# Two-layer conditioned transformer backbone with feed-forward, attention, gating and convolution branches

A Trainium2 kernel in Tile, and a series of changes to it. Each change is traced through the code, then its result is given.

The kernel keeps the 512-token activations resident in SBUF as `X` and streams most weights through `raw` tiles; outside `ada_steps` each is split into a high and a low `F32R` part so that `mm3` forms a near-fp32 product from three matmuls. PSUM is divided into 3 `mm`, 4 `ax` and 1 `st` slots of one bank each. The function `first` overlaps the first modulation vectors, the opening RMS norm and three feed-forward column pairs, with its instructions up to the end of its loop pinned to program order. It is called by the first `ffn`; each of the two layers runs `ffn`, `mix` and `ffn`, while generators in `pend` interleave norms and attention units with the matmuls and `convolve` does the same with the convolution taps. Semaphores and slot releases are generated from the recorded reads and writes of each tile.

## The inputs

The reference program's inputs, by name, type and shape:

~~~text
x: float32 [1, 256, 1024]
c: float32 [1, 1024]
ctx: float32 [1, 256, 1024]
c_ctx: float32 [1024]
w_ada: float32 [2, 1024, 9216]
b_ada: float32 [2, 9216]
norm_g: float32 [2, 3, 1024]
ffn1_w1: float32 [2, 1024, 2816]
ffn1_w3: float32 [2, 1024, 2816]
ffn1_w2: float32 [2, 2816, 1024]
ffn2_w1: float32 [2, 1024, 2816]
ffn2_w3: float32 [2, 1024, 2816]
ffn2_w2: float32 [2, 2816, 1024]
w_in: float32 [2, 1024, 7424]
conv_a_w: float32 [2, 3, 256]
w_a_out: float32 [2, 256, 1024]
sgu_w: float32 [2, 4, 128, 128]
sgu_b: float32 [2, 4, 128]
w_b_out: float32 [2, 256, 1024]
lam_p: float32 [2, 4, 64]
subln_g: float32 [2, 128]
w_c_out: float32 [2, 512, 1024]
conf_dw: float32 [2, 31, 256]
conf_db: float32 [2, 256]
conf_ln_g: float32 [2, 256]
conf_ln_b: float32 [2, 256]
w_d_out: float32 [2, 256, 1024]
w_o: float32 [2, 1024, 1024]
final_g: float32 [1024]
~~~

## The kernel

This version passes the check below.

~~~python
import itertools
from contextlib import ExitStack
import numpy as np
import concourse.bass as bass
import concourse.tile as tile
from concourse import mybir
from concourse._compat import with_exitstack
from concourse.masks import make_identity
F32 = mybir.dt.float32
F32R = mybir.dt.float32r
BF16 = mybir.dt.bfloat16
I32 = mybir.dt.int32
AF = mybir.ActivationFunctionType
ALU = mybir.AluOpType
PSUM = bass.MemoryType.PSUM
P = 128
D = 1024
KD = D // P
SEQ = 256
T = 2 * SEQ
DEPTH = 2
D_FF = 2816
KF = D_FF // P
CW = 256
CONF_K = 31
PAD = CONF_K // 2
HEADS = 4
EPS = 1e-6
NRAW, NW, NA = 6, 3, 36
NMM, NT2 = 3, 5
AHEAD, KEEP_LATE, ADA_LATE = 33, 200, 100
BACK, FRONT = 4, 3
JOIN = 2
HK = 3
DLAG = 2
LOADS = 2
ADA_FROM = 3
CONV = {1: 10, 2: 12}
SUBS = ((0, 8), (8, 16), (16, 22))
GC = float(np.sqrt(2.0 / np.pi))
LAM_INIT = [0.8 - 0.6 * float(np.exp(-0.3 * l)) for l in range(DEPTH)]
X_ = slice(0, SEQ)
C_ = slice(SEQ, T)
ALL = slice(0, T)
def f32(ap):
    return ap.bitcast(F32)
@with_exitstack
def backbone(ctx: ExitStack, tc: tile.TileContext, a: dict, out: bass.AP):
    nc = tc.nc
    pin = [False]
    class Engine:
        def __init__(self, e):
            self.e = e
        def __getattr__(self, name):
            f = getattr(self.e, name)
            if not pin[0]:
                return f
            def g(*x, **y):
                return tc.keep_in_program_order(f(*x, **y))
            return g
    V, S, G, PE, SP = (Engine(e) for e in (nc.vector, nc.scalar, nc.gpsimd, nc.tensor, nc.sync))
    cst = ctx.enter_context(tc.tile_pool(name="cst", bufs=1))
    act = ctx.enter_context(tc.tile_pool(name="act", bufs=1))
    wts = ctx.enter_context(tc.tile_pool(name="wts", bufs=1))
    tmp = ctx.enter_context(tc.tile_pool(name="tmp", bufs=1))
    sml = ctx.enter_context(tc.tile_pool(name="sml", bufs=1))
    psm = ctx.enter_context(tc.tile_pool(name="psm", bufs=NMM, space=PSUM))
    psx = ctx.enter_context(tc.tile_pool(name="psx", bufs=7 - NMM, space=PSUM))
    pst = ctx.enter_context(tc.tile_pool(name="pst", bufs=1, space=PSUM))
    n_ = [0]
    def nm(s):
        n_[0] += 1
        return f"{s}_{n_[0]}"
    def T2(dt=F32, tag="t2", bufs=NT2):
        return tmp.tile([P, T] if dt is not BF16 else [P, 2, T], dt, tag=tag, bufs=bufs, name=nm(tag))
    def A2(dt=F32R):
        return act.tile([P, T], dt, tag="a2", bufs=NA, name=nm("a2"))
    def HL(n):
        if 2 * n > T:
            return A2(), A2()
        t = A2()
        return t[:, :n], t[:, n:2 * n]
    def small(shape, dt=F32, tag="s", bufs=4):
        return sml.tile(shape, dt, tag=tag, bufs=bufs, name=nm(tag))
    def pmm():
        return psm.tile([P, T], F32, tag="mm", name=nm("mm"))
    def pax():
        return psx.tile([P, T], F32, tag="ax", name=nm("ax"))
    def pstat():
        return pst.tile([P, T], F32, tag="st", name=nm("st"))
    mhalf = cst.tile([P, 4], F32, name="mhalf")
    G.memset(mhalf, -0.5)
    s32 = cst.tile([P, KD, 32], F32, name="s32")
    G.memset(s32, 0.0)
    ident = cst.tile([P, P], F32, name="ident")
    make_identity(nc, ident)
    ones = cst.tile([P, 1], F32, name="ones")
    G.memset(ones, 1.0)
    cs = cst.tile([P, KD, 2], F32, name="cs")
    SP.dma_start(cs, a["cs"])
    X = [act.tile([P, T], F32, tag="X", bufs=KD, name=f"X{k}") for k in range(KD)]
    for k in range(KD):
        SP.dma_start(X[k], a["xT"][k])
    def cload(name, shape):
        t = cst.tile(shape, F32, name=f"c_{name}")
        G.dma_start(t, a[name])
        return t
    b_ada = cload("b_ada", [P, DEPTH, 72, 2])
    norm_g = cload("norm_g", [P, DEPTH, 3, KD, 2])
    final_g = cload("final_g", [P, KD])
    rope = cload("rope", [P, 2, SEQ])
    conv_a = cload("conv_a", [P, DEPTH, 2, 3])
    conf_dw = cload("conf_dw", [P, DEPTH, 2, CONF_K])
    conf_v = cload("conf_v", [P, DEPTH, 3, 2])
    subln = cload("subln", [P, DEPTH])
    th = small([P, KD, 2], tag="sc")
    S.activation(th, cs, AF.Tanh, scale=0.5)
    V.tensor_scalar(th, th, 0.5, 0.5, ALU.mult, ALU.add)
    V.tensor_tensor(s32[:, :, 0:2], th, cs, ALU.mult)
    s_b = cst.tile([P, 2, D], F32, name="s_b")
    def silu_b():
        SP.dma_start(s_b, a["cs_b"])
        for s in range(2):
            for o in range(0, D, T):
                th = T2()
                S.activation(th, s_b[:, s, o:o + T], AF.Tanh, scale=0.5)
                V.tensor_scalar(th, th, 0.5, 0.5, ALU.mult, ALU.add)
                V.tensor_tensor(s_b[:, s, o:o + T], th, s_b[:, s, o:o + T], ALU.mult)
    nlam = cst.tile([P, DEPTH], F32, name="nlam")
    sg = cst.tile([P, DEPTH], F32, name="sg")
    def constants():
        pin[0] = True
        lam_p = T2().rearrange("p (l i d) -> p l i d", l=DEPTH, i=4)
        G.dma_start(lam_p, a["lam_p"])
        lt = T2()[:, :DEPTH * 128].rearrange("p (l i d) -> p l i d", l=DEPTH, i=2)
        V.tensor_tensor(lt, lam_p[:, :, 0::2, :], lam_p[:, :, 1::2, :], ALU.mult)
        ls = small([P, DEPTH, 2], tag="ls", bufs=1)
        V.tensor_reduce(ls, lt, mybir.AxisListType.X, ALU.add)
        S.activation(ls, ls, AF.Exp)
        V.tensor_tensor(nlam, ls[:, :, 1], ls[:, :, 0], ALU.subtract)
        for l in range(DEPTH):
            V.tensor_scalar(nlam[:, l:l + 1], nlam[:, l:l + 1], -LAM_INIT[l], None, ALU.add)
            V.tensor_scalar(sg[:, l:l + 1], subln[:, l:l + 1], 1 - LAM_INIT[l], None, ALU.mult)
        pin[0] = False
    mods = [cst.tile([P, 72, 2], F32, name=f"mod{l}") for l in range(DEPTH)]
    nrm_a = [[cst.tile([P, KD, 2], F32, name=f"na{l}{i}") for i in range(3)] for l in range(DEPTH)]
    nrm_b = lambda l, i: mods[l][:, 3 * i * KD:(3 * i + 1) * KD, :]
    gate = [[cst.tile([P, KD, 2], F32, name=f"gt{l}{i}") for i in range(3)] for l in range(DEPTH)]
    def raw_load(src, n, ahead=AHEAD):
        r = wts.tile([P, 1024], F32, tag="raw", bufs=NRAW, name=nm("raw"))
        with tc.high_priority(offset=ahead):
            SP.dma_start(r[:, :n], src)
        return r
    class Weights(list):
        wide = 1024
    def split_to(hi, lo, r, o, n, prio=AHEAD, eng=None):
        with tc.high_priority(offset=prio):
            S.copy(hi[:, :n], r[:, o:o + n])
            step = T if eng is None else SEQ
            for q in range(0, n, step):
                e = min(n, q + step)
                (eng or V).tensor_tensor(lo[:, q:e], r[:, o + q:o + e], f32(hi[:, q:e]), ALU.subtract)
        return hi, lo
    def split(r, o, n, eng=None, prio=AHEAD):
        hi = wts.tile([P, 1024], F32R, tag="whi", bufs=NW, name=nm("whi"))
        lo = wts.tile([P, 1024], F32R, tag="wlo", bufs=NW, name=nm("wlo"))
        return Weights([split_to(hi, lo, r, o, n, prio, eng)])
    kept = {}
    def half_tiles(r, prio):
        w = Weights(split_to(A2(), A2(), r, x, T, prio) for x in range(0, 1024, T))
        w.wide = T
        return w
    def keep(key, src, n=2048):
        for o in range(0, n, 1024):
            r = raw_load(src[:, o:o + 1024], 1024)
            kept.setdefault(key, []).append(half_tiles(r, -KEEP_LATE))
    def pair(key, src, pinned=False):
        if key in kept:
            return kept[key]
        rs = [raw_load(src[:, o:o + 1024], 1024) for o in (0, 1024)]
        pin[0] = pinned
        ws = [split(r, 0, 1024) for r in rs]
        pin[0] = False
        return ws
    def mm3(ps, lhs, rhs, start, stop):
        (lh, ll), (rh, rl) = lhs, rhs
        PE.matmul(ps, lh, rh, start=start, stop=False)
        PE.matmul(ps, lh, rl, start=False, stop=False)
        PE.matmul(ps, ll, rh, start=False, stop=stop)
    def wk(w, k, n=P):
        i, o = divmod(k * n, w.wide)
        return tuple(x[:, o:o + n] for x in w[i])
    def cols(t, c):
        return t[0][:, c], t[1][:, c]
    def mods_ready(l, j, k):
        i, what = divmod(j, 3)
        v = mods[l][:, j * KD + k.start:j * KD + k.stop, :]
        if what == 1:
            V.scalar_tensor_tensor(nrm_a[l][i][:, k, :], v, 1.0, norm_g[:, l, i, k, :], ALU.add, ALU.mult)
        elif what == 2:
            V.tensor_scalar(gate[l][i][:, k, :], v, 1.0 if i == 1 else 0.25, None, ALU.mult)
    def ada_steps(l, js):
        for j in js:
            for k in range(KD):
                m = j * KD + k
                r = raw_load(a["w_ada"][l, m // 2][:, m % 2 * D:(m % 2 + 1) * D], D)
                with tc.high_priority(offset=-ADA_LATE):
                    for s in range(2):
                        junk = T2(BF16)
                        V.tensor_tensor_reduce(out=junk.rearrange("p a b -> p (a b)"),
                                               in0=r, in1=s_b[:, s, :], scale=1.0,
                                               scalar=0.0, op0=ALU.mult, op1=ALU.add,
                                               accum_out=mods[l][:, m, s:s + 1])
                yield
            v = mods[l][:, j * KD:(j + 1) * KD, :]
            V.tensor_tensor(v, v, b_ada[:, l, j * KD:(j + 1) * KD, :], ALU.add)
            mods_ready(l, j, slice(0, KD))
    def first_load(k):
        r = [A2(F32) for _ in range(4)]
        for x in range(4):
            SP.dma_start(r[x], a["w_ada0"][k][:, x * T:(x + 1) * T])
        return r, raw_load(a["ffn_a0"][k], 768, 0)
    def ada_first(k, r):
        ps = pax()
        for kk in range(KD):
            j = kk % 4
            PE.matmul(ps[32 * j:32 * j + 32, :256], s32[:, kk, :], r[kk // 2][:, kk % 2 * 256:(kk % 2 + 1) * 256],
                      start=kk < 4, stop=kk >= 4)
        sb = T2()
        S.copy(sb[:, :256], ps[:, :256])
        yield
        pt = pax()
        for b in range(2):
            PE.transpose(pt[:, b * P:(b + 1) * P], sb[:, b * P:(b + 1) * P], ident)
        m = small([P, 2, 2], tag="m0")
        V.tensor_reduce(m, pt[:, :256].rearrange("p (b j x) -> p b x j", b=2, j=4)[:, :, 0:2, :],
                        mybir.AxisListType.X, ALU.add)
        o = mods[0][:, 0:16, :].rearrange("p (j k) s -> p j k s", j=2)[:, :, k, :]
        V.tensor_tensor(o, m, b_ada[:, 0, 0:16, :].rearrange("p (j k) s -> p j k s", j=2)[:, :, k, :], ALU.add)
        mods_ready(0, 1, slice(k, k + 1))
    def rsqrt(v, n):
        y = small([P, n], tag=f"ry{n}")
        G.tensor_tensor(y, v, mhalf[:, :n], ALU.pow)
        return y
    def bcast(ps, col):
        PE.matmul(ps, col.to_broadcast([P, P]), ident, start=True, stop=True)
    sq_acc = {}
    def square_in(m, c):
        key = c.start
        if key not in sq_acc:
            sq_acc[key] = tmp.tile([P, SEQ], F32, tag="ssq", bufs=2, name=nm("ssq"))
            S.activation(sq_acc[key], X[m][:, c], AF.Square)
            return
        sq = T2()
        if m == KD - 1:
            V.tensor_tensor(sq[:, :SEQ], X[m][:, c], X[m][:, c], ALU.mult)
        else:
            S.activation(sq[:, :SEQ], X[m][:, c], AF.Square)
        V.tensor_tensor(sq_acc[key], sq[:, :SEQ], sq_acc[key], ALU.add)
    rms_out = []
    def rms(c, acc=None):
        if acc is None:
            acc = sq_acc.pop(c.start)
        nt = (c.stop - c.start) // P
        ps = pstat()
        for t in range(nt):
            PE.matmul(ps[:, t:t + 1], acc[:, t * P:(t + 1) * P], ones, start=True, stop=True)
        v = small([P, nt], tag="ms")
        V.tensor_scalar(v, ps[:, :nt], 1.0 / D, EPS, ALU.mult, ALU.add)
        y = rsqrt(v, nt)
        yield
        pb = pax()
        for t in range(nt):
            bcast(pb[:, t * P:(t + 1) * P], y[:, t:t + 1])
        rms_out.append(pb[:, :nt * P])
    def modulate(l, i, c, h, rb, k):
        s = c.start // SEQ
        t = T2()
        V.scalar_tensor_tensor(t[:, c], X[k][:, c], nrm_a[l][i][:, k, s:s + 1], rb, ALU.mult, ALU.mult)
        yield
        b = nrm_b(l, i)[:, k, s:s + 1]
        S.activation(h[k][0][:, c], t[:, c], AF.Identity, bias=b)
        V.scalar_tensor_tensor(h[k][1][:, c], t[:, c], b, f32(h[k][0][:, c]), ALU.add, ALU.subtract)
    def modulated(l, i, c, h):
        yield from rms(c)
        rb = rms_out.pop()
        for k in range(KD):
            for _ in modulate(l, i, c, h, rb, k):
                pass
            if k % HK == HK - 1:
                yield
    def h_tiles():
        return [tuple(act.tile([P, T], F32R, tag=f"h{x}", bufs=KD, name=nm("h" + x)) for x in "hl")
                for k in range(KD)]
    def residual(m, ps, l, i, c):
        for s in range(c.start // SEQ, c.stop // SEQ):
            xs = slice(s * SEQ, (s + 1) * SEQ)
            V.scalar_tensor_tensor(X[m][:, xs], ps[:, s * SEQ - c.start:(s + 1) * SEQ - c.start],
                                   gate[l][i][:, m, s:s + 1], X[m][:, xs], ALU.mult, ALU.add)
    def together(ws, h, cc):
        m = cc.stop - cc.start
        qs = [pmm() for _ in ws]
        for k in range(len(h)):
            for q, w in zip(qs, ws):
                mm3(q[:, :m], wk(w, k), cols(h[k], cc), k == 0, k == len(h) - 1)
        return qs
    def halves(c):
        return [slice(o, o + SEQ) for o in range(c.start, c.stop, SEQ)]
    pend = []
    def later(g):
        pend.append(g)
        return g
    def tick():
        for g in list(pend):
            try:
                next(g)
            except StopIteration:
                pend.remove(g)
    def settle(g):
        while g in pend:
            try:
                next(g)
            except StopIteration:
                pend.remove(g)
    def order(ms, c, front=0, back=0):
        if c.stop - c.start == SEQ:
            return [(m, c, True) for m in ms]
        x, y = halves(c)
        f, b = ms[:front], ms[len(ms) - back:]
        def apart(one):
            return [(m, x, True) for m in one] + [(m, y, m != one[-1]) for m in one[::-1]]
        return apart(f) + [(m, c, True) for m in ms[front:len(ms) - back]] + apart(b)
    class Norms:
        def __init__(self, l, i):
            self.l, self.i, self.h, self.g = l, i, None, {}
            self.left = {0: KD, SEQ: KD}
        def add(self, m, c):
            for hh in halves(c):
                square_in(m, hh)
                self.left[hh.start] -= 1
                if not self.left[hh.start]:
                    self.g[hh.start] = later(self.make(hh))
        def make(self, hh):
            self.h = self.h or h_tiles()
            return modulated(self.l, self.i, hh, self.h)
        def need(self, c):
            for hh in halves(c):
                if hh.start in self.g:
                    settle(self.g[hh.start])
            return self.h
    class Final(Norms):
        def __init__(self):
            self.h, self.g, self.left = None, {}, {0: KD}
            self.xg = [A2(F32).rearrange("p (k t) -> p k t", k=2) for _ in range(KD // 2)]
        def make(self, c):
            yield from rms(c)
            rb = rms_out.pop()
            for o in range(0, KD, 2):
                t = T2().rearrange("p (k t) -> p k t", k=2)
                V.tensor_tensor(t, self.xg[o // 2], rb.unsqueeze(1).to_broadcast([P, 2, SEQ]), ALU.mult)
                (SP if o % 4 else S).dma_start(out[:, o:o + 2, :], t)
        def add(self, m, c):
            super().add(m, c)
            S.mul(self.xg[m // 2][:, m % 2, :], X[m][:, c], final_g[:, m:m + 1])
    def swiglu(ps, g, cc):
        m = cc.stop - cc.start
        t = T2()
        S.activation(t[:, :m], ps[0][:, :m], AF.Tanh, scale=0.5)
        u = T2()
        V.scalar_tensor_tensor(u[:, :m], t[:, :m], 1.0, ps[0][:, :m], ALU.add, ALU.mult)
        V.tensor_tensor(u[:, :m], u[:, :m], ps[1][:, :m], ALU.mult)
        S.copy(g[0][:, cc], u[:, :m])
        V.tensor_tensor(g[1][:, cc], u[:, :m], f32(g[0][:, cc]), ALU.subtract)
    def ffn(l, f, src, c, nxt, ada=(), first=None, ahead=()):
        i = 2 * f
        pre = {}
        ada = iter(ada)
        for lo_j, hi_j in SUBS:
            g = {}
            js = list(range(lo_j, hi_j))
            if lo_j == 0 and first is not None:
                g = first()
                js = js[len(g):]
            g.update({j: HL(c.stop - c.start) for j in js})
            for j, cc, fresh in order(js, c, front=FRONT if lo_j == 0 and first is None else 0):
                h = src.need(cc)
                if c == X_ and lo_j == j == 0:
                    pre[2] = pair(None, a["ffn_a"][l, f, 2], True)
                if fresh:
                    w = pre.pop(j) if j in pre else pair(("ffn", j), a["ffn_a"][l, f, j])
                m = cc.stop - cc.start
                if lo_j == 0 and j < 2:
                    ps = together(w, h, cc)
                else:
                    ps = []
                    for y in range(2):
                        ps += together(w[y:y + 1], h, cc)
                        if first is not None or j >= ADA_FROM or lo_j:
                            next(ada, None)
                swiglu(ps, g[j], cc)
                if kept and cc.stop == c.stop and j == (0 if c == ALL else 1):
                    kept.clear()
                tick()
                if hi_j == KF and j >= hi_j - len(ahead):
                    ahead[j - hi_j]()
            nk = hi_j - lo_j
            last = hi_j == KF
            ws = {}
            qs = {}
            for n, (m, cc, fresh) in enumerate(order(list(range(KD)), c, back=BACK if last else 0)):
                for x in (range(JOIN) if n == 0 else (m,) if n >= JOIN and fresh else ()):
                    r = raw_load(a["ffn_b"][l, f, x][:, lo_j * P:hi_j * P], nk * P)
                    ws[x] = split(r, 0, nk * P)
                if n == 0:
                    qs = dict(enumerate(together([ws[x] for x in range(JOIN)], [g[lo_j + k] for k in range(nk)], cc)))
                q = qs.pop(m) if m in qs else together([ws[m]], [g[lo_j + k] for k in range(nk)], cc)[0]
                residual(m, q, l, i, cc)
                if last:
                    nxt.add(m, cc)
                else:
                    next(ada, None)
                tick()
        for _ in ada:
            pass
    def to_hl(src, n=T):
        hi, lo = HL(n)
        S.copy(hi[:, :n], src)
        V.tensor_tensor(lo[:, :n], src, f32(hi[:, :n]), ALU.subtract)
        return hi, lo
    def mix(l, nrm, c, nxt, ahead=()):
        n = c.stop - c.start
        ns = n // SEQ
        nt = n // P
        halves_c = halves(c)
        h = nrm.need(X_)
        W = SEQ + 2 * PAD
        def v3(x):
            return x[:, :n].rearrange("p (s t) -> p s t", t=SEQ)
        def feat(w, cc=c):
            return together([w], nrm.need(cc), cc)[0]
        def half(src, i):
            r = raw_load(src[:, 1024 * i:1024 * (i + 1)], 1024)
            return split(r, 0, 1024)
        cos, sin = rope[:, 0, :], rope[:, 1, :]
        swap = list(range(16, 32)) + list(range(16))
        def rotary(f, ps):
            S.copy(f, ps)
            rot = T2()
            V.stream_shuffle(rot[:, X_], f, swap)
            V.tensor_tensor(rot[:, X_], rot[:, X_], sin, ALU.mult)
            G.tensor_tensor(f, f, cos, ALU.mult)
            V.tensor_tensor(f, rot[:, X_], f, ALU.add)
        class Head:
            rows = (slice(0, 64), slice(64, P))
            def __init__(self, hd):
                self.hd = hd
                self.q = [HL(n) for _ in range(2)]
                for m in range(2):
                    G.memset(f32(self.q[m][1])[self.rows[1 - m], :n], 0.0)
                self.k = (A2(), A2())
                self.of = A2(F32)
            def put_q(self, ps, cc):
                w = cc.stop - cc.start
                src = ps
                if cc.start == 0:
                    f = T2()
                    rotary(f[:, X_], ps[:, X_])
                    self.split_q(f[:, X_], X_)
                    if cc.stop == T:
                        self.split_q(ps[:, C_], C_)
                else:
                    self.split_q(ps[:, :w], cc)
            def split_q(self, f, cc):
                for m in range(2):
                    own, other = self.rows[m], self.rows[1 - m]
                    hi, lo = self.q[m]
                    S.copy(hi[own, cc], f[own])
                    S.copy(hi[other, cc], f[own])
                    V.tensor_tensor(lo[own, cc], f[own], f32(hi[own, cc]), ALU.subtract)
            def put_k(self, ps, cc):
                parts = []
                if cc.start == 0:
                    f = T2()
                    rotary(f[:, X_], ps[:, X_])
                    parts.append((f[:, X_], X_))
                if cc.stop == T:
                    parts.append((ps[:, C_.start - cc.start:C_.stop - cc.start], C_))
                for p, x in parts:
                    for m in range(2):
                        own, other = self.rows[m], self.rows[1 - m]
                        S.copy(self.k[m][own, x], p[own])
                        V.tensor_tensor(self.k[m][other, x], p[own], f32(self.k[m][own, x]), ALU.subtract)
        heads = {}
        def qk_fill(hd):
            src = a["w_qk"][l, hd]
            w = pair(None, src)
            heads[hd] = H = Head(hd)
            H.put_q(feat(w[0]), c)
            yield
            H.put_k(feat(w[1], ALL), ALL)
            yield
        vv = [(A2(), A2()) for _ in range(4)]
        def values(cc):
            nrm.need(cc)
            ts = range(cc.start // P, cc.stop // P)
            pv = {t: pmm() for t in ts}
            for b in range(2):
                for s, w in enumerate(pair(("v", b), a["w_v"][l][:, 2048 * b:2048 * (b + 1)])):
                    for k2 in range(2):
                        k = 4 * b + 2 * s + k2
                        for t in ts:
                            mm3(pv[t], cols(h[k], slice(t * P, (t + 1) * P)), wk(w, k2, 512), k == 0, k == KD - 1)
                tick()
            for t in ts:
                S.copy(vv[t][0], pv[t])
                V.tensor_tensor(vv[t][1], pv[t], f32(vv[t][0]), ALU.subtract)
        def begin():
            heads[0] = H = Head(0)
            w = pair("qk", a["w_qk"][l, 0])
            q, k = together(w, nrm.need(X_), X_)
            H.put_q(q, X_)
            H.put_k(k, X_)
            tick()
            values(X_)
            w = pair("qk", a["w_qk"][l, 0])
            qk = together(w[-ns:], nrm.need(C_), C_)
            H.put_k(qk.pop(), C_)
            if qk:
                H.put_q(qk.pop(), C_)
            tick()
            values(C_)
            kept.clear()
        on = [None] * HEADS
        def unit(H, s, qt, at, es):
            qs, ks = (X_, ALL) if s == 0 else (C_, C_)
            nk = ks.stop - ks.start
            nkt = nk // P
            q0 = qs.start + qt * P
            sums = small([P, 2], tag="sums")
            nb = small([P, 2], tag="nb")
            sc = []
            for m in range(2):
                ps = pax()
                for j, q in enumerate(H.q[m]):
                    PE.matmul(ps[:, :nk], q[:, q0:q0 + P], H.k[m][:, ks], start=j == 0, stop=j == 1)
                V.tensor_reduce(nb[:, m:m + 1], ps[:, :nk], mybir.AxisListType.X, ALU.max)
                sc.append(ps)
            V.tensor_scalar(nb, nb, -0.125, None, ALU.mult)
            pr = []
            for m in range(2):
                p = T2()
                S.activation(p[:, :nk], sc[m][:, :nk], AF.Exp, bias=nb[:, m:m + 1], scale=0.125,
                             accum_out=sums[:, m:m + 1])
                pr.append(p)
            rc = small([P, 1], tag="rc")
            V.reciprocal(rc, sums[:, 1:2])
            V.tensor_scalar(rc, rc, nlam[:, l:l + 1], sums[:, 0:1], ALU.mult, ALU.mult)
            V.scalar_tensor_tensor(pr[1][:, :nk], pr[1][:, :nk], rc, pr[0][:, :nk], ALU.mult, ALU.add)
            V.tensor_scalar(es[:, qt:qt + 1], sums[:, 0:1], sums[:, 0:1], EPS, ALU.mult, ALU.mult)
            yield
            pt = pax()
            for t in range(nkt):
                PE.transpose(pt[:, t * P:(t + 1) * P], pr[1][:, t * P:(t + 1) * P], ident)
            for t2 in range(nkt // 2):
                src = pt[:, t2 * 256:t2 * 256 + 256].rearrange("p (t q) -> p t q", q=P)
                dst = [x.rearrange("p (t q) -> p t q", q=SEQ)[:, :, qt * P:(qt + 1) * P] for x in at[t2]]
                S.copy(dst[0], src)
                V.tensor_tensor(dst[1], src, f32(dst[0]), ALU.subtract)
            if qt == 0:
                return
            yield
            po = pax()[:, :SEQ]
            for t in range(nkt):
                va = cols(vv[ks.start // P + t], slice(H.hd * P, (H.hd + 1) * P))
                mm3(po, va, cols(at[t // 2], slice((t % 2) * SEQ, (t % 2 + 1) * SEQ)), t == 0, t == nkt - 1)
            sq = T2()
            S.activation(H.of[:, qs], po, AF.Identity, scale=sg[:, l:l + 1])
            S.activation(sq[:, X_], po, AF.Square)
            yield
            ps = pstat()
            for t in range(2):
                PE.matmul(ps[:, t:t + 1], sq[:, t * P:(t + 1) * P], ones, start=True, stop=True)
            v = small([P, 2], tag="ms")
            V.scalar_tensor_tensor(v, ps[:, :2], 1.0 / P, es, ALU.mult, ALU.add)
            y = rsqrt(v, 2)
            yield
            pb = pstat()
            for t in range(2):
                bcast(pb[:, t * P:(t + 1) * P], y[:, t:t + 1])
            V.tensor_tensor(H.of[:, qs], pb[:, :SEQ], H.of[:, qs], ALU.mult)
            if s == 0:
                on[H.hd] = HL(n)
            hi, lo = on[H.hd]
            S.copy(hi[:, qs], H.of[:, qs])
            V.tensor_tensor(lo[:, qs], H.of[:, qs], f32(hi[:, qs]), ALU.subtract)
        def gelu2(dst, ps, m):
            s1 = T2()
            S.activation(s1[:, :m], ps, AF.Square)
            V.scalar_tensor_tensor(s1[:, :m], s1[:, :m], 1 / 0.044715, ps, ALU.add, ALU.mult)
            S.activation(s1[:, :m], s1[:, :m], AF.Tanh, scale=0.044715 * GC)
            V.scalar_tensor_tensor(dst, s1[:, :m], 1.0, ps, ALU.add, ALU.mult)
        def ln_stats(z, mv, t2):
            for t in range(2):
                st = small([P, 6], tag="bn")
                V.bn_stats(st, z[:, t * 256:(t + 1) * 256])
                V.bn_aggr(mv[:, 2 * t2 + t, :], st)
        def ln_apply(zs, mv, eps):
            vr = small([P, nt], tag="ms")
            V.tensor_scalar(vr, mv[:, :, 1], eps, None, ALU.add)
            rs = rsqrt(vr, nt)
            for t in range(nt):
                zz = zs[t // 2][:, (t % 2) * 256:(t % 2 + 1) * 256]
                V.tensor_scalar(zz, zz, mv[:, t, 0:1], rs[:, t:t + 1], ALU.subtract, ALU.mult)
        vn, u2, yb = [], [], []
        ws_ = []
        def v_fill():
            r = raw_load(a["sgu_wT"][l], 512)
            ws_.append(Weights([split_to(A2(), A2(), r, 0, 512)]))
            w = pair(None, a["w_bv"][l])
            mv = small([P, nt, 2], tag="mv", bufs=2)
            zv = []
            for t2 in range(nt // 2):
                q = pmm()
                for t in range(2):
                    for k in range(KD):
                        tt = c.start + (2 * t2 + t) * P
                        mm3(q[:, t * 256:(t + 1) * 256], cols(h[k], slice(tt, tt + P)),
                            wk(w[k // 4], k % 4, 256), k == 0, k == KD - 1)
                z = A2(F32)
                gelu2(z, q, T)
                ln_stats(z, mv, t2)
                zv.append(z)
                yield
            ln_apply(zv, mv, 4 * EPS)
            vn.extend(to_hl(z) for z in zv)
        def u_fill():
            w = pair(None, a["w_bu"][l])
            for ct in range(2):
                q = feat(w[ct])
                u2.append(A2(F32))
                gelu2(u2[ct][:, :n], q[:, :n], n)
                yield
        def spatial():
            ws = ws_[0]
            sb = small([P, 2, P], tag="sgub", bufs=1)
            S.dma_start(sb, a["sgu_b"][l])
            for ct in range(2):
                sf = T2()
                for t2 in range(nt // 2):
                    ps = pax()
                    for t in range(2):
                        mm3(ps[:, t * 256:(t + 1) * 256],
                            cols(vn[t2], slice(t * 256 + ct * P, t * 256 + (ct + 1) * P)),
                            wk(ws, ct, 256), True, True)
                    for g in range(2):
                        rows = slice(64 * g, 64 * g + 64)
                        src = ps[rows].rearrange("p (t x) -> p t x", t=2)[:, :, g * P:(g + 1) * P]
                        dst = sf[rows, t2 * 256:(t2 + 1) * 256].rearrange("p (t x) -> p t x", t=2)
                        V.tensor_tensor(dst, src, sb[rows, ct:ct + 1, :].to_broadcast([64, 2, P]), ALU.add)
                V.scalar_tensor_tensor(sf[:, :n], sf[:, :n], 0.5, u2[ct][:, :n], ALU.mult, ALU.mult)
                yb.append(to_hl(sf[:, :n], n))
                yield
        dwh = small([P, 2, CONF_K], tag="dwh", bufs=1)
        pin[0] = True
        V.tensor_scalar(dwh, conf_dw[:, l], 0.5, None, ALU.mult)
        gb = small([P, 2, 2], tag="gb", bufs=1)
        V.tensor_scalar(gb, conf_v[:, l, 1:3, :], 0.5, None, ALU.mult)
        pin[0] = False
        accs, yd = [], []
        def padded():
            pd = tmp.tile([P, 2, W], F32, tag="pad", bufs=2, name=nm("pad"))
            G.memset(pd, 0.0)
            return pd
        def d_fill():
            for ct in range(2):
                w = pair(None, a["w_d"][l, ct])
                pa = feat(w[0])
                yield
                pb = feat(w[1])
                t = T2()
                S.activation(t[:, :n], pb[:, :n], AF.Tanh, scale=0.5)
                pd = padded()
                V.scalar_tensor_tensor(pd[:, :ns, PAD:PAD + SEQ], v3(t), 1.0, v3(pa), ALU.add, ALU.mult)
                accs.append(A2(F32))
                taps.append(taps_of(pd, v3(accs[ct]), ct))
                yield
        taps, done = [], []
        def taps_of(pd, acc, ct):
            for j in range(CONF_K):
                src = pd[:, :ns, j:j + SEQ]
                if j == 0:
                    V.tensor_scalar(acc, src, dwh[:, ct, 0:1], conf_v[:, l, 0, ct:ct + 1], ALU.mult, ALU.add)
                else:
                    V.scalar_tensor_tensor(acc, src, dwh[:, ct, j:j + 1], acc, ALU.mult, ALU.add)
                yield
        def convolve(m):
            for _ in range(m):
                while taps and next(taps[0], taps) is taps:
                    taps.pop(0)
        def conf_norm():
            mv = small([P, nt, 2], tag="mv", bufs=2)
            zts = []
            for t2 in range(nt // 2):
                pt = pax()
                for t in range(2):
                    for ct in range(2):
                        tt = 2 * t2 + t
                        PE.transpose(pt[:, t * 256 + ct * P:t * 256 + (ct + 1) * P],
                                     accs[ct][:, tt * P:(tt + 1) * P], ident)
                z = A2(F32)
                S.copy(z, pt)
                ln_stats(z, mv, t2)
                zts.append(z)
            ln_apply(zts, mv, EPS)
            yield
            for ct in range(2):
                pt = pax()
                for tt in range(nt):
                    PE.transpose(pt[:, tt * P:(tt + 1) * P],
                                 zts[tt // 2][:, (tt % 2) * 256 + ct * P:(tt % 2) * 256 + (ct + 1) * P], ident)
                t = T2()
                S.activation(t[:, :n], pt[:, :n], AF.Tanh, bias=gb[:, 1, ct:ct + 1], scale=gb[:, 0, ct:ct + 1])
                y = T2()
                S.activation(y[:, :n], pt[:, :n], AF.Identity, bias=gb[:, 1, ct:ct + 1], scale=gb[:, 0, ct:ct + 1])
                V.scalar_tensor_tensor(y[:, :n], t[:, :n], 1.0, y[:, :n], ALU.add, ALU.mult)
                yd.append(to_hl(y[:, :n], n))
                yield
        ya = []
        def a_fill():
            for ct in range(2):
                w = pair(None, a["w_a"][l, ct])
                pc = feat(w[0])
                cg = T2()
                S.copy(cg[:, :n], pc[:, :n])
                yield
                px = feat(w[1])
                pd = padded()
                V.tensor_tensor(pd[:, :ns, 1:1 + SEQ], v3(cg), v3(px), ALU.mult)
                acc = A2(F32)
                av = v3(acc)
                V.tensor_scalar(av, pd[:, :ns, 0:SEQ], conv_a[:, l, ct, 0:1], None, ALU.mult)
                for j in (1, 2):
                    V.scalar_tensor_tensor(av, pd[:, :ns, j:j + SEQ], conv_a[:, l, ct, j:j + 1], av,
                                           ALU.mult, ALU.add)
                yield
                pg = feat(half(a["w_a"][l, 2], ct))
                V.tensor_tensor(acc[:, :n], acc[:, :n], pg[:, :n], ALU.mult)
                ya.append(to_hl(acc[:, :n], n))
                yield
        begin()
        others = itertools.chain(v_fill(), u_fill(), a_fill())
        per = 1 if ns == 2 else 2
        for hd in range(HEADS):
            H = heads[hd]
            fill = qk_fill(hd + 1) if hd < HEADS - 1 else iter(())
            for s in range(ns):
                at = [(A2(), A2()) for _ in range(2 if s == 0 else 1)]
                es = small([P, 2], tag="es", bufs=6)
                for qt in range(2):
                    later(unit(H, s, qt, at, es))
                    tick()
                    for _ in range(per):
                        if next(fill, fill) is fill:
                            next(others, None)
        for _ in others:
            tick()
        later(spatial())
        for _ in d_fill():
            tick()
        def gate_of(w):
            q = feat(w)
            t = A2(F32)
            S.activation(t[:, :n], q[:, :n], AF.Tanh, scale=0.5)
            tick()
            return t
        def gated(w, kk, ys, t, tot):
            q = pax()
            for k, y in enumerate(ys):
                mm3(q[:, :n], wk(w, kk + k), cols(y, slice(0, n)), k == 0, k == len(ys) - 1)
            V.scalar_tensor_tensor(t[:, :n], t[:, :n], 1.0, q[:, :n], ALU.add, ALU.mult)
            if tot is not None:
                V.tensor_tensor(t[:, :n], t[:, :n], tot[:, :n], ALU.add)
            return t
        tots = []
        for m in range(KD):
            w = pair(None, a["w_g"][l, m][:, 0:2048])
            ts = [gate_of(w[0]), gate_of(w[1])]
            convolve(CONV[ns])
            ts.append(gate_of(half(a["w_g"][l, m], 2)))
            if m == 0:
                while len(pend):
                    tick()
            w = half(a["w_out"][l, m], 0)
            tot = None
            for b, ys in enumerate((ya, yb, on)):
                tot = gated(w, 2 * b, ys, ts[b], tot)
            tots.append(tot)
            if not taps and not done:
                done.append(later(conf_norm()))
        convolve(2 * CONF_K)
        if not done:
            done.append(later(conf_norm()))
        merged = []
        ts = []
        ahead = list(ahead)
        dos = []
        for m in range(KD + DLAG):
            if ns == 1 and m in (1, 3):
                dos.append(half_tiles(raw_load(a["w_do"][l, len(dos)], 1024), AHEAD))
            if m < KD:
                ts.append(gate_of(half(a["w_g"][l, m], 3)))
            if m == DLAG - 1:
                settle(done[0])
            m -= DLAG
            if m < 0:
                continue
            if ns == 2 and m % 4 == 0:
                w = split(raw_load(a["w_do"][l, m // 4], 1024), 0, 1024)
            elif ns == 1:
                w = dos[m // 4]
            tot = gated(w, 2 * (m % 4), yd, ts[m], tots[m])
            hi, lo = HL(n)
            S.activation(hi[:, :n], tot[:, :n], AF.Copy, scale=0.5)
            V.scalar_tensor_tensor(lo[:, :n], tot[:, :n], 0.5, f32(hi[:, :n]), ALU.mult, ALU.subtract)
            merged.append((hi, lo))
            if m % 4 == 3 and ahead:
                ahead.pop(0)()
        ws = {}
        for n, (m, cc, fresh) in enumerate(order(list(range(KD)), c, back=BACK)):
            lc = slice(cc.start - c.start, cc.stop - c.start)
            for x in (range(JOIN) if n == 0 else (m,) if n >= JOIN and fresh else ()):
                ws[x] = split(raw_load(a["w_o"][l, x], 1024), 0, 1024)
            if n == 0:
                qs = dict(enumerate(together([ws[x] for x in range(JOIN)], merged, lc)))
            q = qs.pop(m) if m in qs else together([ws[m]], merged, lc)[0]
            residual(m, q, l, 1, cc)
            nxt.add(m, cc)
            tick()
    n0 = Norms(0, 0)
    n0.h = h_tiles()
    def first():
        pin[0] = True
        loads = [first_load(k) for k in range(LOADS)]
        acc = A2(F32)
        S.activation(acc, X[0], AF.Square)
        for k in range(1, KD):
            sq = A2(F32)
            S.activation(sq, X[k], AF.Square)
            V.tensor_tensor(acc, sq, acc, ALU.add)
        norm = rms(ALL, acc)
        next(norm)
        ada = ada_first(0, loads[0][0])
        next(ada)
        next(ada, None)
        for _ in norm:
            pass
        rb = rms_out.pop()
        ps = [pmm() for _ in range(3)] + [pax() for _ in range(2)] + [pstat()]
        def ready(k):
            parts = [modulate(0, 0, c, n0.h, rb[:, c], k) for c in (X_, C_)]
            for g in parts:
                next(g)
            w = split(loads[k][1], 0, 768, G)
            for g in parts:
                next(g, None)
            return w
        w = ready(0)
        for k in range(KD):
            if k + LOADS < KD:
                loads.append(first_load(k + LOADS))
            steps = [lambda j=j: mm3(ps[j], wk(w, j), n0.h[k], k == 0, k == KD - 1) for j in range(6)]
            if k < KD - 1:
                ada = ada_first(k + 1, loads[k + 1][0])
                steps.insert(0, lambda: next(ada))
                steps.insert(2 if k else 3, lambda: next(ada, None))
            for f in steps:
                f()
            if k < KD - 1:
                w = ready(k + 1)
        pin[0] = False
        g = {j: (A2(), A2()) for j in range(3)}
        for j in range(3):
            swiglu(ps[2 * j:2 * j + 2], g[j], ALL)
        silu_b()
        constants()
        return g
    def for_ffn(l, f):
        return [lambda j=j: keep(("ffn", j), a["ffn_a"][l, f, j]) for j in range(2)]
    def for_mix(l):
        return [lambda: keep("qk", a["w_qk"][l, 0])] + [
            lambda b=b: keep(("v", b), a["w_v"][l][:, 2048 * b:2048 * (b + 1)]) for b in range(2)]
    n1, n2 = Norms(0, 1), Norms(0, 2)
    ffn(0, 0, n0, ALL, n1, ada_steps(0, range(2, 9)), first, for_mix(0))
    mix(0, n1, ALL, n2, for_ffn(0, 1))
    n3 = Norms(1, 0)
    ffn(0, 1, n2, ALL, n3, ada_steps(1, range(6)), None, for_ffn(1, 0))
    n4 = Norms(1, 1)
    ffn(1, 0, n3, ALL, n4, ada_steps(1, range(6, 9)), None, for_mix(1))
    n5 = Norms(1, 2)
    mix(1, n4, X_, n5, for_ffn(1, 1))
    fin = Final()
    ffn(1, 1, n5, X_, fin)
    fin.need(X_)
def _layout(i):
    f = lambda x: np.ascontiguousarray(x, dtype=np.float32)
    L = DEPTH
    g = {}
    cat = np.concatenate([i["x"][0], i["ctx"][0]], axis=0)
    g["xT"] = f(cat.T.reshape(KD, P, T))
    g["cs"] = f(np.stack([i["c"][0], i["c_ctx"]], -1).reshape(KD, P, 2).transpose(1, 0, 2))
    def kp(w, n):
        *b, K, M = w.shape
        w = w.reshape(*b, K // P, P, M // n, n)
        nb = len(b)
        w = np.moveaxis(w, (nb + 2, nb + 1), (nb, nb + 1))
        return w.reshape(*b, M // n, P, K // P * n)
    g["cs_b"] = f(np.broadcast_to(np.stack([i["c"][0], i["c_ctx"]]), (P, 2, D)))
    wa = i["w_ada"].reshape(L, KD, P, 9216)
    g["w_ada0"] = f(wa[0, ..., :2048].reshape(KD, P, 2, KD, P).transpose(3, 1, 0, 2, 4).reshape(KD, P, 2048))
    g["w_ada"] = f(i["w_ada"].transpose(0, 2, 1).reshape(L, 36, 2, P, D).transpose(0, 1, 3, 2, 4).reshape(L, 36, P, 2 * D))
    twice = lambda x: np.repeat(x[..., None], 2, axis=-1)
    g["b_ada"] = f(twice(i["b_ada"].reshape(L, 72, P).transpose(2, 0, 1)))
    g["norm_g"] = f(twice(i["norm_g"].reshape(L, 3, KD, P).transpose(3, 0, 1, 2)))
    g["final_g"] = f(i["final_g"].reshape(KD, P).T)
    g["ffn_a"] = f(np.stack([np.concatenate([kp(i[f"ffn{k}_w1"], P), kp(i[f"ffn{k}_w3"], P)], -1)
                             for k in (1, 2)], 1))
    g["ffn_a0"] = f(np.stack([i["ffn1_w1"][0, :, :384].reshape(KD, P, 3, P),
                              i["ffn1_w3"][0, :, :384].reshape(KD, P, 3, P)], 3).reshape(KD, P, 768))
    g["ffn_b"] = f(np.stack([kp(i[f"ffn{k}_w2"], P) for k in (1, 2)], 1))
    w = i["w_in"]
    t = kp(w, P)
    two = lambda x, y: np.concatenate([t[:, x], t[:, y]], -1)
    g["w_a"] = f(np.stack([two(2, 4), two(3, 5), two(0, 1)], 1))
    g["w_bu"] = f(two(6, 7))
    g["w_bv"] = f(kp(w[..., 1024:1280], 256)[:, 0])
    g["w_qk"] = f(np.stack([two(10 + j, 14 + j) for j in range(HEADS)], 1))
    g["w_v"] = f(kp(w[..., 2304:2816], 512)[:, 0])
    g["w_d"] = f(np.stack([two(22, 24), two(23, 25)], 1))
    g["w_g"] = f(np.concatenate([t[:, 26 + 8 * b:34 + 8 * b] for b in range(4)], -1))
    g["w_out"] = f(np.concatenate([kp(i[n], P) for n in ("w_a_out", "w_b_out", "w_c_out")], -1))
    d = kp(i["w_d_out"], P)
    g["w_do"] = f(np.concatenate([d[:, x::4] for x in range(4)], -1))
    g["w_o"] = f(kp(i["w_o"], P))
    g["sgu_wT"] = f(i["sgu_w"].transpose(0, 3, 1, 2).reshape(L, P, 512))
    g["sgu_b"] = f(np.repeat(i["sgu_b"].reshape(L, 2, 2, 1, P), 64, axis=3).reshape(L, 2, P, P).transpose(0, 2, 1, 3))
    g["conv_a"] = f(i["conv_a_w"].reshape(L, 3, 2, P).transpose(3, 0, 2, 1))
    g["conf_dw"] = f(i["conf_dw"].reshape(L, CONF_K, 2, P).transpose(3, 0, 2, 1))
    g["conf_v"] = f(np.stack([i["conf_db"], i["conf_ln_g"], i["conf_ln_b"]], 1).reshape(L, 3, 2, P).transpose(3, 0, 1, 2))
    g["subln"] = f(i["subln_g"].T)
    g["lam_p"] = f(np.broadcast_to(i["lam_p"], (P, L, 4, 64)))
    tok = np.arange(SEQ)
    inv = (10000.0 ** (-np.arange(16, dtype=np.float32) / np.float32(16))).astype(np.float32)
    d = np.arange(P) % 64
    pos = np.where((d // 32 == 0)[:, None], (tok // 64)[None], (tok % 64)[None]).astype(np.float32)
    ang = (pos * inv[d % 16][:, None]).astype(np.float32)
    sign = np.where((d % 32) // 16 == 0, -1.0, 1.0).astype(np.float32)[:, None]
    g["rope"] = f(np.stack([np.cos(ang), np.sin(ang) * sign], 1))
    return g
def kernel(**inputs):
    import concourse.bacc as bacc
    from concourse.bass_utils import run_bass_kernel_spmd
    nc = bacc.Bacc("TRN2", target_bir_lowering=False, num_devices=1)
    arrays = _layout({k: np.asarray(v) for k, v in inputs.items()})
    aps = {k: nc.dram_tensor(f"in_{k}", v.shape, F32, kind="ExternalInput").ap() for k, v in arrays.items()}
    out = nc.dram_tensor("out_xT", (P, KD, SEQ), F32, kind="ExternalOutput").ap()
    with tile.TileContext(nc) as tc:
        backbone(tc, aps, out)
    r = run_bass_kernel_spmd(nc, [{f"in_{k}": v for k, v in arrays.items()}], core_ids=[0])
    o = r.results[0]["out_xT"].reshape(P, KD, SEQ)
    return np.ascontiguousarray(o.transpose(2, 1, 0)).reshape(1, SEQ, D)
~~~

## The check

Each version is built for the chip and then run in the instruction-level simulator with its race detector on. The run must end, and the outputs must be finite and agree with the reference within bounds. A version can fail by a data race (a PSUM bank conflict among them), a semaphore race, a deadlock, NaN or inf, wrong values, a read of memory that it has not written, or a refusal by the build. The simulator fills memory that was never written with NaN and refuses most reads of bytes that still belong to an earlier tile. Tile gives a tile its slot at its first write; tiles of one tag take their slots in the order in which the code first writes them, while other ready work may be reordered; a deadlock over slots is found when the kernel is built.

## Change 1, to the kernel above

~~~diff
--- before.py
+++ after.py
@@ -33,7 +33,7 @@
 JOIN = 2
 HK = 3
 DLAG = 2
-LOADS = 2
+LOADS = 3
 ADA_FROM = 3
 CONV = {1: 10, 2: 12}
 SUBS = ((0, 8), (8, 16), (16, 22))
@@ -98,15 +98,20 @@
     G.memset(ones, 1.0)
     cs = cst.tile([P, KD, 2], F32, name="cs")
     SP.dma_start(cs, a["cs"])
-    X = [act.tile([P, T], F32, tag="X", bufs=KD, name=f"X{k}") for k in range(KD)]
-    for k in range(KD):
-        SP.dma_start(X[k], a["xT"][k])
-    def cload(name, shape):
+    X2 = [act.tile([P, 2, T], F32, tag="X", bufs=KD // 2, name=f"X{k}") for k in range(KD // 2)]
+    for k in range(KD // 2):
+        SP.dma_start(X2[k], a["xT"][:, 2 * k:2 * k + 2, :])
+    X = [X2[k // 2][:, k % 2, :] for k in range(KD)]
+    late = []
+    def cload(name, shape, now=False):
         t = cst.tile(shape, F32, name=f"c_{name}")
-        G.dma_start(t, a[name])
+        if now:
+            G.dma_start(t, a[name])
+        else:
+            late.append((t, a[name]))
         return t
-    b_ada = cload("b_ada", [P, DEPTH, 72, 2])
-    norm_g = cload("norm_g", [P, DEPTH, 3, KD, 2])
+    b_ada = cload("b_ada", [P, DEPTH, 72, 2], True)
+    norm_g = cload("norm_g", [P, DEPTH, 3, KD, 2], True)
     final_g = cload("final_g", [P, KD])
     rope = cload("rope", [P, 2, SEQ])
     conv_a = cload("conv_a", [P, DEPTH, 2, 3])
@@ -118,14 +123,18 @@
     V.tensor_scalar(th, th, 0.5, 0.5, ALU.mult, ALU.add)
     V.tensor_tensor(s32[:, :, 0:2], th, cs, ALU.mult)
     s_b = cst.tile([P, 2, D], F32, name="s_b")
+    def late_loads():
+        SP.dma_start(s_b, a["cs_b"])
+        for t, src in late + list(zip(sgu_b, (a["sgu_b"][l] for l in range(DEPTH)))):
+            SP.dma_start(t, src)
     def silu_b():
-        SP.dma_start(s_b, a["cs_b"])
         for s in range(2):
             for o in range(0, D, T):
                 th = T2()
                 S.activation(th, s_b[:, s, o:o + T], AF.Tanh, scale=0.5)
                 V.tensor_scalar(th, th, 0.5, 0.5, ALU.mult, ALU.add)
                 V.tensor_tensor(s_b[:, s, o:o + T], th, s_b[:, s, o:o + T], ALU.mult)
+    sgu_b = [cst.tile([P, 2, P], F32, name=f"sgub{l}") for l in range(DEPTH)]
     nlam = cst.tile([P, DEPTH], F32, name="nlam")
     sg = cst.tile([P, DEPTH], F32, name="sg")
     def constants():
@@ -642,8 +651,7 @@
                 yield
         def spatial():
             ws = ws_[0]
-            sb = small([P, 2, P], tag="sgub", bufs=1)
-            S.dma_start(sb, a["sgu_b"][l])
+            sb = sgu_b[l]
             for ct in range(2):
                 sf = T2()
                 for t2 in range(nt // 2):
@@ -843,21 +851,27 @@
         loads = [first_load(k) for k in range(LOADS)]
         acc = A2(F32)
         S.activation(acc, X[0], AF.Square)
-        for k in range(1, KD):
+        for k in range(1, KD - 2):
             sq = A2(F32)
             S.activation(sq, X[k], AF.Square)
             V.tensor_tensor(acc, sq, acc, ALU.add)
-        norm = rms(ALL, acc)
-        next(norm)
+        norms = []
+        for c in (X_, C_):
+            for k in range(KD - 2, KD):
+                sq = A2(F32)
+                S.activation(sq[:, c], X[k][:, c], AF.Square)
+                V.tensor_tensor(acc[:, c], sq[:, c], acc[:, c], ALU.add)
+            norms.append(rms(c, acc[:, c]))
+            next(norms[-1])
         ada = ada_first(0, loads[0][0])
         next(ada)
+        for g in norms:
+            next(g, None)
+        rb = [rms_out.pop(0) for _ in norms]
         next(ada, None)
-        for _ in norm:
-            pass
-        rb = rms_out.pop()
         ps = [pmm() for _ in range(3)] + [pax() for _ in range(2)] + [pstat()]
         def ready(k):
-            parts = [modulate(0, 0, c, n0.h, rb[:, c], k) for c in (X_, C_)]
+            parts = [modulate(0, 0, c, n0.h, rb[c.start // SEQ], k) for c in (X_, C_)]
             for g in parts:
                 next(g)
             w = split(loads[k][1], 0, 768, G)
@@ -868,6 +882,8 @@
         for k in range(KD):
             if k + LOADS < KD:
                 loads.append(first_load(k + LOADS))
+            elif k + LOADS == KD:
+                late_loads()
             steps = [lambda j=j: mm3(ps[j], wk(w, j), n0.h[k], k == 0, k == KD - 1) for j in range(6)]
             if k < KD - 1:
                 ada = ada_first(k + 1, loads[k + 1][0])
@@ -906,7 +922,7 @@
     L = DEPTH
     g = {}
     cat = np.concatenate([i["x"][0], i["ctx"][0]], axis=0)
-    g["xT"] = f(cat.T.reshape(KD, P, T))
+    g["xT"] = f(cat.T.reshape(KD, P, T).transpose(1, 0, 2))
     g["cs"] = f(np.stack([i["c"][0], i["c_ctx"]], -1).reshape(KD, P, 2).transpose(1, 0, 2))
     def kp(w, n):
         *b, K, M = w.shape
~~~

The change loads X in pairs, defers most constant loads, keeps `sgu_b` resident, raises `LOADS` to 3 and computes the opening norm as two half-width `rms` generators. Two things are to be checked: whether every deferred constant is written by `late_loads` before its first reader, and whether the `psx` slots suffice for both `rms` outputs, two accumulators in `ps` and the tiles of `ada_first`.

`b_ada` and `norm_g` are passed `True` and load at once; of the `cload` tiles, the loop of `first` reads only these two, in `ada_first` and `mods_ready`. The six deferred `cload` tiles, `s_b` and `sgu_b` are written by `late_loads` at k = 5, since 5 + 3 equals `KD`. Their readers, `silu_b()`, `ada_steps`, `constants()`, `mix` and `Final`, all run after the loop. That place holds.

`psx` has 7 - 3 = 4 slots. Each `rms` takes its own `pb = pax()`, read by `modulate` up to `ready(7)`: two slots stay held. At k = 0 the tiles of `ada_first(1, ...)` pass through the other two, then `mm3` first writes `ps[3]` and `ps[4]`, which keep them until `swiglu`.

At k = 1 the first matmul of `ada_first(2, ...)` needs a fifth slot. Both `pb` tiles wait for `ready(2)` to `ready(7)`, and `ready(2)` needs `nrm_a` from this very `ada_first`. `ps[3]` and `ps[4]` wait for matmuls up to k = 7, pinned behind the blocked one on the tensor engine. The circle closes with 4 of 4 slots held.

Verdict: it deadlocks.

Result: the version deadlocked.

~~~text
DeadlockException: Deadlock detected!
Tile pad_1135_5332 (needed by I-5333, InstMemset from kernel.py::680) is waiting for a slot of tag 'pad' of pool 'tmp' (bufs=2); all of that tag's slots are held by pad_1038_4906, pad_1098_5139.
Tile ax_83_336 (needed by I-337, InstMatmult from kernel.py::59) is waiting for a slot of tag 'ax' of pool 'psx' (bufs=4); all of that tag's slots are held by ax_51_233, ax_52_236, ax_58_249, ax_59_250.
Tile raw_175_758 (needed by I-759, InstDMACopy from kernel.py::161) is waiting for a slot of tag 'raw' of pool 'wts' (bufs=6); all of that tag's slots are held by raw_108_454, raw_121_514, raw_32_177, raw_69_274, raw_82_334, raw_95_394.
If the tiles on a line above must be live at the same time, raise bufs= for their tag or give some of them another tag.
  line 982, in kernel: with tile.TileContext(nc) as tc:
~~~

## Change 2, to the kernel above

~~~diff
--- before.py
+++ after.py
@@ -33,7 +33,7 @@
 JOIN = 2
 HK = 3
 DLAG = 2
-LOADS = 2
+LOADS = 3
 ADA_FROM = 3
 CONV = {1: 10, 2: 12}
 SUBS = ((0, 8), (8, 16), (16, 22))
@@ -98,15 +98,20 @@
     G.memset(ones, 1.0)
     cs = cst.tile([P, KD, 2], F32, name="cs")
     SP.dma_start(cs, a["cs"])
-    X = [act.tile([P, T], F32, tag="X", bufs=KD, name=f"X{k}") for k in range(KD)]
-    for k in range(KD):
-        SP.dma_start(X[k], a["xT"][k])
-    def cload(name, shape):
+    X2 = [act.tile([P, 2, T], F32, tag="X", bufs=KD // 2, name=f"X{k}") for k in range(KD // 2)]
+    for k in range(KD // 2):
+        SP.dma_start(X2[k], a["xT"][:, 2 * k:2 * k + 2, :])
+    X = [X2[k // 2][:, k % 2, :] for k in range(KD)]
+    late = []
+    def cload(name, shape, now=False):
         t = cst.tile(shape, F32, name=f"c_{name}")
-        G.dma_start(t, a[name])
+        if now:
+            G.dma_start(t, a[name])
+        else:
+            late.append((t, a[name]))
         return t
-    b_ada = cload("b_ada", [P, DEPTH, 72, 2])
-    norm_g = cload("norm_g", [P, DEPTH, 3, KD, 2])
+    b_ada = cload("b_ada", [P, DEPTH, 72, 2], True)
+    norm_g = cload("norm_g", [P, DEPTH, 3, KD, 2], True)
     final_g = cload("final_g", [P, KD])
     rope = cload("rope", [P, 2, SEQ])
     conv_a = cload("conv_a", [P, DEPTH, 2, 3])
@@ -118,14 +123,18 @@
     V.tensor_scalar(th, th, 0.5, 0.5, ALU.mult, ALU.add)
     V.tensor_tensor(s32[:, :, 0:2], th, cs, ALU.mult)
     s_b = cst.tile([P, 2, D], F32, name="s_b")
+    def late_loads():
+        SP.dma_start(s_b, a["cs_b"])
+        for t, src in late + list(zip(sgu_b, (a["sgu_b"][l] for l in range(DEPTH)))):
+            SP.dma_start(t, src)
     def silu_b():
-        SP.dma_start(s_b, a["cs_b"])
         for s in range(2):
             for o in range(0, D, T):
                 th = T2()
                 S.activation(th, s_b[:, s, o:o + T], AF.Tanh, scale=0.5)
                 V.tensor_scalar(th, th, 0.5, 0.5, ALU.mult, ALU.add)
                 V.tensor_tensor(s_b[:, s, o:o + T], th, s_b[:, s, o:o + T], ALU.mult)
+    sgu_b = [cst.tile([P, 2, P], F32, name=f"sgub{l}") for l in range(DEPTH)]
     nlam = cst.tile([P, DEPTH], F32, name="nlam")
     sg = cst.tile([P, DEPTH], F32, name="sg")
     def constants():
@@ -258,7 +267,7 @@
             S.activation(sq[:, :SEQ], X[m][:, c], AF.Square)
         V.tensor_tensor(sq_acc[key], sq[:, :SEQ], sq_acc[key], ALU.add)
     rms_out = []
-    def rms(c, acc=None):
+    def rms(c, acc=None, pb=None):
         if acc is None:
             acc = sq_acc.pop(c.start)
         nt = (c.stop - c.start) // P
@@ -269,10 +278,11 @@
         V.tensor_scalar(v, ps[:, :nt], 1.0 / D, EPS, ALU.mult, ALU.add)
         y = rsqrt(v, nt)
         yield
-        pb = pax()
+        o = 0 if pb is None else c.start
+        pb = pb or pax()
         for t in range(nt):
-            bcast(pb[:, t * P:(t + 1) * P], y[:, t:t + 1])
-        rms_out.append(pb[:, :nt * P])
+            bcast(pb[:, o + t * P:o + (t + 1) * P], y[:, t:t + 1])
+        rms_out.append(pb[:, o:o + nt * P])
     def modulate(l, i, c, h, rb, k):
         s = c.start // SEQ
         t = T2()
@@ -642,8 +652,7 @@
                 yield
         def spatial():
             ws = ws_[0]
-            sb = small([P, 2, P], tag="sgub", bufs=1)
-            S.dma_start(sb, a["sgu_b"][l])
+            sb = sgu_b[l]
             for ct in range(2):
                 sf = T2()
                 for t2 in range(nt // 2):
@@ -843,21 +852,28 @@
         loads = [first_load(k) for k in range(LOADS)]
         acc = A2(F32)
         S.activation(acc, X[0], AF.Square)
-        for k in range(1, KD):
+        for k in range(1, KD - 2):
             sq = A2(F32)
             S.activation(sq, X[k], AF.Square)
             V.tensor_tensor(acc, sq, acc, ALU.add)
-        norm = rms(ALL, acc)
-        next(norm)
+        norms = []
+        pb = pax()
+        for c in (X_, C_):
+            for k in range(KD - 2, KD):
+                sq = A2(F32)
+                S.activation(sq[:, c], X[k][:, c], AF.Square)
+                V.tensor_tensor(acc[:, c], sq[:, c], acc[:, c], ALU.add)
+            norms.append(rms(c, acc[:, c], pb))
+            next(norms[-1])
         ada = ada_first(0, loads[0][0])
         next(ada)
+        for g in norms:
+            next(g, None)
+        rb = [rms_out.pop(0) for _ in norms]
         next(ada, None)
-        for _ in norm:
-            pass
-        rb = rms_out.pop()
         ps = [pmm() for _ in range(3)] + [pax() for _ in range(2)] + [pstat()]
         def ready(k):
-            parts = [modulate(0, 0, c, n0.h, rb[:, c], k) for c in (X_, C_)]
+            parts = [modulate(0, 0, c, n0.h, rb[c.start // SEQ], k) for c in (X_, C_)]
             for g in parts:
                 next(g)
             w = split(loads[k][1], 0, 768, G)
@@ -868,6 +884,8 @@
         for k in range(KD):
             if k + LOADS < KD:
                 loads.append(first_load(k + LOADS))
+            elif k + LOADS == KD:
+                late_loads()
             steps = [lambda j=j: mm3(ps[j], wk(w, j), n0.h[k], k == 0, k == KD - 1) for j in range(6)]
             if k < KD - 1:
                 ada = ada_first(k + 1, loads[k + 1][0])
@@ -906,7 +924,7 @@
     L = DEPTH
     g = {}
     cat = np.concatenate([i["x"][0], i["ctx"][0]], axis=0)
-    g["xT"] = f(cat.T.reshape(KD, P, T))
+    g["xT"] = f(cat.T.reshape(KD, P, T).transpose(1, 0, 2))
     g["cs"] = f(np.stack([i["c"][0], i["c_ctx"]], -1).reshape(KD, P, 2).transpose(1, 0, 2))
     def kp(w, n):
         *b, K, M = w.shape
~~~

The change pairs the X loads, defers most constant loads, raises `LOADS` to 3 and splits the opening norm into two `rms` halves that broadcast into one shared `pb`. Two things are to be checked: whether the `psx` slots cover `pb`, two accumulators in `ps` and each tile of `ada_first`, and whether both halves' broadcasts survive in one bank despite `start=True` on each matmul.

`psx` has 4 slots. One `pax()` makes `pb`, handed to both `rms` calls, so it holds one slot until `ready(7)`. `ps[3]` and `ps[4]` hold two from k = 0 until `swiglu` after the loop. The fourth serves `ada_first`: `S.copy(sb[:, :256], ps[:, :256])` is the last read of its accumulator, then the transposes write `pt`, which `V.tensor_reduce` reads last. Neither reader needs a later tile, so 3 + 1 slots suffice.

With `o` equal to `c.start`, the halves write columns 0-255 and 256-511 of `pb`: four matmuls of 128 columns in one 2 KiB bank. The Trainium skill, "PSUM — Partial Sum Buffer", states that a first matmul clears the bank's `has_written` bits but not its data. Each broadcast is a complete group and nothing accumulates onto `pb` afterwards, so the earlier columns keep their values. All four are written before `ready(0)` reads `rb`.

The sums are whole too: X[0], five squares from `range(1, KD - 2)` and two per half make 8. The deferred tiles are written by `late_loads` at k = 5, and all their readers are traced after the loop.

Verdict: it passes the check.

Result: the version passed the check.

## Change 3, on top of change 2

~~~diff
--- before.py
+++ after.py
@@ -33,7 +33,7 @@
 JOIN = 2
 HK = 3
 DLAG = 2
-LOADS = 3
+LOADS = 2
 ADA_FROM = 3
 CONV = {1: 10, 2: 12}
 SUBS = ((0, 8), (8, 16), (16, 22))
~~~

The change lowers `LOADS` from 3 to 2, so that `first` issues two of its `first_load` calls ahead of the loop instead of three. Two things are to be checked: whether `loads[k + 1]` is always appended before `ada_first` and `ready` use it, and whether the `elif k + LOADS == KD` branch still runs `late_loads` once, ahead of every reader of the deferred tiles.

`loads` has 2 entries when the loop starts. For k = 0 to 5, `k + LOADS < KD` holds and `first_load(k + LOADS)` is appended before `steps` is built, which makes the length k + 3. Iteration k then uses `loads[k + 1][0]` in `ada_first` and `loads[k + 1][1]` in `ready(k + 1)`, both inside the list. At k = 6 the list has all 8 entries and index 7 is its last. At k = 7 the guard `k < KD - 1` skips both uses.

`k + LOADS == KD` is true at k = 6 alone; at k = 7 the sum is 9 and neither branch runs. So `late_loads` runs once, inside the loop. Of the `cload` tiles, the loop itself reads only `b_ada` and `norm_g`, which were loaded at the start with `True`. `silu_b()` reads `s_b` and `constants()` reads `subln`, both after the loop; `mix` reads `rope`, `conv_a`, `conf_dw`, `conf_v` and `sgu_b`, and `Final` reads `final_g`. Each of these reads is traced behind its DMA write and waits for it.

Verdict: it passes the check.

Result: the version passed the check.

## Change 4, on top of change 2

~~~diff
--- before.py
+++ after.py
@@ -652,7 +652,8 @@
                 yield
         def spatial():
             ws = ws_[0]
-            sb = sgu_b[l]
+            sb = small([P, 2, P], tag="sgub", bufs=1)
+            S.dma_start(sb, a["sgu_b"][l])
             for ct in range(2):
                 sf = T2()
                 for t2 in range(nt // 2):
~~~

The change makes `spatial` load `a["sgu_b"][l]` into its own single-buffered `sgub` tile again, while `late_loads` still fills the resident `sgu_b` tiles. Two things are to be checked: whether SBUF has room for the `sgub` slot beside the resident `sgu_b` tiles, and whether the one `sgub` slot is released by the first call of `mix` before the second call's DMA writes it.

Per partition, `act` takes 120 KiB: 36 `a2` and 16 `h` tiles of 2 KiB, and 16 KiB for the X pairs. `wts` takes twelve 4 KiB tiles, 48 KiB. `tmp` takes about 16.5 KiB and `cst` about 17.75 KiB, the two resident `sgu_b` tiles of 1 KiB included. `sml` comes to about 2.8 KiB with the `sgub` slot of 2 × 128 × 4 bytes = 1 KiB. The sum is about 205 KiB, and the Trainium skill, "SBUF — State Buffer", gives about 208 KiB as usable, so the slot fits.

Each call of `mix` runs `later(spatial())` once. In the first call `sb` is written by one DMA and read by 2 × 2 × 2 = 8 vector adds. These need only `ps`, `sf` and `sb`, and the loop over `d_fill()` that follows ticks four times, of which the first two trace all eight inside that call. The release follows the eighth add, and none of the eight depends on the second call, so the second DMA waits and then gets the slot. The resident `sgu_b` tiles are written and simply not read.

Verdict: it passes the check.

Result: the version passed the check.
